# A change to a kernel

A Trainium2 kernel in raw Bass. Each change is traced through the code before it is run; then its result is given, and at the end why.

## The inputs

From the reference program:

~~~python
D_MODEL = 1024
BATCH = 1
SEQ = 2048
DEPTH = 1
CHUNK = 64
HEAD_DIM = 64
FOX_HEADS = 8
SWA_HEADS = 8
SWA_KV_HEADS = 2
WINDOW = 128
WINDOW_CHUNKS = WINDOW // CHUNK
Q_BLOCK = 128
FOX_WIDTH = FOX_HEADS * HEAD_DIM
SWA_WIDTH = SWA_HEADS * HEAD_DIM
SWA_KV_WIDTH = SWA_KV_HEADS * HEAD_DIM
SPLIT_SIZES = (FOX_WIDTH, FOX_WIDTH, FOX_WIDTH, FOX_HEADS, FOX_WIDTH,
               SWA_WIDTH, SWA_KV_WIDTH, SWA_KV_WIDTH, SWA_WIDTH,
               D_MODEL, D_MODEL)
D_IN = sum(SPLIT_SIZES)
EPS = 1e-6
NEG_INF = -1e30
kernel_name = "hybrid_fox_swa_gated_block"
_drawn_inputs = setup_inputs
def setup_inputs(seed: int = 0) -> dict:
    key = jax.random.key(seed)
    ks = jax.random.split(key, 16)
    f32 = jnp.float32
    nrm = lambda k, shape, s: jax.random.normal(k, shape, f32) * s
    return {
        "x": nrm(ks[0], (BATCH, SEQ, D_MODEL), 1.0),
        "c": nrm(ks[1], (BATCH, D_MODEL), 1.0),
        "w_ada": nrm(ks[2], (DEPTH, D_MODEL, 3 * D_MODEL), 0.5 * D_MODEL ** -0.5),
        "b_ada": nrm(ks[3], (DEPTH, 3 * D_MODEL), 0.01),
        "norm_g": 1.0 + nrm(ks[4], (DEPTH, D_MODEL), 0.02),
        "w_in": nrm(ks[5], (DEPTH, D_MODEL, D_IN), D_MODEL ** -0.5),
        "b_forget": jax.random.uniform(ks[6], (DEPTH, FOX_HEADS), f32, 1.0, 4.0),
        "fox_q_g": 1.0 + nrm(ks[7], (DEPTH, HEAD_DIM), 0.02),
        "fox_k_g": 1.0 + nrm(ks[8], (DEPTH, HEAD_DIM), 0.02),
        "w_o_fox": nrm(ks[9], (DEPTH, FOX_WIDTH, D_MODEL), FOX_WIDTH ** -0.5),
        "swa_q_g": 1.0 + nrm(ks[10], (DEPTH, HEAD_DIM), 0.02),
        "swa_k_g": 1.0 + nrm(ks[11], (DEPTH, HEAD_DIM), 0.02),
        "swa_sinks": nrm(ks[12], (DEPTH, SWA_HEADS), 0.5),
        "w_o_swa": nrm(ks[13], (DEPTH, SWA_WIDTH, D_MODEL), SWA_WIDTH ** -0.5),
        "w_out": nrm(ks[14], (DEPTH, D_MODEL, D_MODEL), D_MODEL ** -0.5),
    }
def setup_inputs(seed=0):
    import zlib
    import numpy as np
    out = dict(_drawn_inputs(seed))
    spreads = {}
    factors = {'b_ada': 8.0,
     'norm_g': 8.0,
     'fox_q_g': 8.0,
     'fox_k_g': 8.0,
     'swa_q_g': 8.0,
     'swa_k_g': 8.0,
     'swa_sinks': 8.0}
    for name, (base, spread) in spreads.items():
        noise = np.random.default_rng([zlib.crc32(name.encode()), seed]).standard_normal(out[name].shape)
        drawn = base * np.exp(spread * noise) if base else spread * noise
        out[name] = __import__('jax').numpy.asarray(drawn.astype(out[name].dtype))
    for name, factor in factors.items():
        out[name] = (out[name] * factor).astype(out[name].dtype)
    return out
~~~

## The kernel

This version passes the check below. Parts that the changes do not touch are left out, as marked.

~~~python
from contextlib import ExitStack
import math
import numpy as np
import concourse.bass as bass
from concourse import mybir
from concourse.alu_op_type import AluOpType as ALU
F32 = mybir.dt.float32
F32R = mybir.dt.float32r
BF16 = mybir.dt.bfloat16
ACT = mybir.ActivationFunctionType
AX = mybir.AxisListType
P = 128
D = 1024
S = 2048
# ... lines 15 to 17 left out
FOX_H, SWA_H, KV_H = 8, 8, 2
FW, SW, KW = FOX_H * HD, SWA_H * HD, KV_H * HD
CHUNK = 64
COLS = 512
# ... lines 22 to 33 left out
R_Q, R_K, R_QB, R_KB = 0, FW, 2 * FW, 2 * FW + SW
# ... lines 35 to 64 left out
def condition_and_norm(nc, io, keep, dram):
    ctx = ExitStack()
    sb = lambda name, shape, dt=F32: ctx.enter_context(nc.sbuf_tensor(name, shape, dt))
    sem = lambda name: ctx.enter_context(nc.semaphore(name))
# ... lines 69 to 81 left out
    with ctx:
# ... lines 83 to 101 left out
        one_done, ada_added, cols_done, cols_read, ab_ready = (sem("p_" + n) for n in ("one", "ada", "cols", "colsr", "ab"))
# ... lines 103 to 337 left out
def project(nc, io, keep, dram, early):
    ctx = ExitStack()
    sb = lambda name, shape, dt=F32: ctx.enter_context(nc.sbuf_tensor(name, shape, dt))
    sem = lambda name: ctx.enter_context(nc.semaphore(name))
# ... lines 342 to 353 left out
    with ctx:
# ... lines 355 to 415 left out
        def _(sp):
# ... lines 417 to 448 left out
            for t in range(TT):
                sp.wait_ge(st_dve, TT + t + 1)
                low, high = (dram["v"][t * P:(t + 1) * P, 0:FOX_H, half * HD:(half + 1) * HD] for half in range(2))
                by_head = lambda tile: tile[:].rearrange("p (h d) -> p h d", d=HD)
                sp.dma_start(high, by_head(st[t % ST])).then_inc(stored[t % ST], 16)
                sp.dma_start(low, by_head(qn[t % 2])).then_inc(vl_stored[t % 2], 16)
# ... lines 455 to 569 left out
        def _(act):
# ... lines 571 to 630 left out
            for b in range(NT):
                cols = slice(b * COLS, (b + 1) * COLS)
                act.wait_ge(mm_done, T_F + b + 1)
                steps.did(nc.scalar.activation(fu[b], bank[b % BANKS][0:FOX_H, :], ACT.Identity, bias=bf[:, 0:1]))
                steps.settle(nc.scalar.activation(fl[:, cols], bank[b % BANKS][0:FOX_H, :], ACT.Abs, bias=bf[:, 0:1]))
# ... lines 636 to 638 left out
            def gate_group(i, another):
                if not another:
                    early.tables(act)
                for t in range(TT):
# ... lines 643 to 649 left out
                    if not another and 0 <= t - FIRST < len(early.turns):
                        early.rows(act, t - FIRST)
# ... lines 652 to 655 left out
        def _(dve):
# ... lines 657 to 676 left out
            def normalise(g, t, heads, gain, copy_v):
                w, u = heads * HD, t % 2
                n = g * TT + t
                by_head = lambda ap: ap[:, 0:w].rearrange("p (h d) -> p h d", d=HD)
                dve.wait_ge(sq_done, n + 1)
                steps.settle(nc.vector.tensor_reduce(var[:, u, 0:heads], by_head(sq), AX.X, ALU.add))
# ... lines 683 to 693 left out
                nc.vector.tensor_tensor(by_head(qn[u]), by_head(bank[t % BANKS]),
# ... lines 695 to 697 left out
                nc.vector.tensor_tensor(by_head(qn[u]), by_head(qn[u]),
# ... lines 699 to 752 left out
                nc.vector.tensor_tensor(gacc[:, n * 512:(n + 1) * 512], gbank[n][0:1, :], gacc[:, n * 512:(n + 1) * 512],
                                        ALU.add).then_inc(g_acc, 1)
            dve.wait_ge(ln_done, 1)
            for b in range(NT):
                part = fl[:, b * COLS:(b + 1) * COLS]
                steps.settle(nc.vector.tensor_scalar(fu[b], fu[b], 0.0, None, ALU.min))
                steps.settle(nc.vector.tensor_tensor(fu[b], part, fu[b], ALU.subtract))
                steps.settle(nc.vector.tensor_tensor_scan(part, one[:].to_broadcast([FOX_H, COLS]), fu[b],
                                                          fl[:, b * COLS - 1:b * COLS] if b else 0.0,
                                                          ALU.mult, ALU.add))
                steps.settle(nc.vector.tensor_copy(fhi[b], part))
                nc.vector.tensor_tensor(flo[b], part, fu[b], ALU.subtract).then_inc(f_done, 1)
            with dve.Fori(0, N_G - 1) as i:
                split_low(i + (G_G + 1))
            dve.wait_ge(f_stored, 32 * NT)
            dve.wait_ge(w_split, RAW + KT * (G_G + N_G + W0))
            early.maxima(dve)
class Room:
    def __init__(self, nc, free):
        self.nc, self.free = nc, [list(gap) for gap in free]
    def __call__(self, name, shape, dt=F32, at=None):
        size = math.prod(shape[1:]) * 4
        size += -size % 32
        if at is None:
            gap = next(g for g in self.free if g[1] - g[0] >= size)
            at = gap[0]
            gap[0] += size
        return self.nc.alloc_sbuf_tensor_at(name, shape, dt, offset=at)
def attention(nc, io, keep, dram, outer):
    sem = lambda name: outer.enter_context(nc.semaphore(name))
    ident = keep["ident"]
    JB = 4
    QW = S // JB
    GH = SWA_H // KV_H
    WIN = 3 * CHUNK
    NB = FOX_H * JB
    slope = lambda h: 2.0 ** -(8.0 * (h + 1) / SWA_H)
    steps = []
    first, last, holder = {}, {}, {}
    unit = 0
    for i in range(NB):
        j = i % JB
        key_steps = [(x,) for x in range(JB * j + 1)] + [(JB * j + 1, JB * j + 3), (JB * j + 2,)]
        units = ((0, 1, 1, 2) if i >= JB else (0, 0, 0, 4))[j]
        cuts = [len(key_steps) * (m + 1) // (units + 1) for m in range(units)]
        first["f", i] = len(steps)
        for m, tiles in enumerate(key_steps):
            if m in cuts:
                holder["s", unit] = i
                first["s", unit] = len(steps)
                steps += [("s", unit, part) for part in (("A", "B") if unit >= 2 else ("A",))]
                last["s", unit] = len(steps) - 1
                unit += 1
            steps.append(("f", i, tiles))
        last["f", i] = len(steps) - 1
        holder["f", i] = i + 1
    values_read = {}
    for n, (kind, i, tiles) in enumerate(steps):
        if kind == "f":
            values_read.update({(i, x // JB): n + 1 for x in tiles})
    NS = len(steps)
    blocks = sorted(last, key=lambda b: last[b])
    NBLK = len(blocks)
    number = {b: e for e, b in enumerate(blocks)}
    ends = {last[b]: e for e, b in enumerate(blocks)}
    out_bank = lambda kind, i: (holder[kind, i] + 1) % 2
    before, user = {}, {}
    for b in sorted(first, key=lambda b: first[b]):
        before[b] = user.get(out_bank(*b))
        user[out_bank(*b)] = b
    def parts_of_step(n):
        kind, i, tiles = steps[n]
        parts, at = [], 0
        for x in tiles:
            w = (i % JB + 1) * QW - max(x * P, i % JB * QW)
            parts.append((x, slice(at, at + w), w))
            at += w
        return parts
    def shape_of(n):
        kind, i, x = steps[n]
# ... lines 833 to 842 stand in the diff
    timed = []
    for kind, starts in (("f", [(i, first["f", i]) for i in range(NB)]), ("s", [(t, first["s", 2 * t]) for t in range(TT)])):
        due = NS
        for i, start in reversed(starts):
            due = min(start - (TILE_LEAD if (kind, i) != ("s", 2) else 11), due)
            if (kind, i) == ("s", 0):
                due = TABLES_AT + 8.5
            timed.append((due + (ROW_LAG if start > 16 else 1), kind, i, None, None))
            if kind == "f":
                tiles = [(a, c) for a in range(JB) for c in range(i % JB + 1)]
            else:
                tiles = [(g, half) for g in range(KV_H) for half in range(2)]
            for a, c in reversed(tiles):
                timed.append((due, kind, i, a, c))
                due -= SPACING[kind] if (kind, i) != ("s", 0) else 0.5
    timed = [d[1:] for d in sorted(reversed(timed), key=lambda d: d[0])], sorted(d[0] for d in timed)
    NE = 3
    is_early = lambda it: it[0] == "f" and it[1] < NE
    turns_early, row_of = [], None
    for i in range(NE):
        tiles = [it for it in timed[0] if it[:2] == ("f", i) and it[2] is not None]
        for m in range(0, len(tiles), 2):
            turns_early.append(([row_of] if row_of and not m else []) + tiles[m:m + 2])
        row_of = ("f", i, None, None)
    turns_early.append([row_of])
    early_items = [it for turn in turns_early for it in turn]
    NU = len(early_items)
    later = [(it, due) for it, due in zip(*timed) if not is_early(it)]
    START = -AHEAD
    items = early_items + [it for it, due in later]
    at = [None] * NU + [max(math.floor(due), 1 + u // 2) for u, (it, due) in enumerate(later)]
    at_step = {n: [u for u, d in enumerate(at) if d == n] for n in range(START, NS)}
    early_turns = [[early_items.index(it) for it in turn] for turn in turns_early]
    item_no = {it: u for u, it in enumerate(items)}
    SETUP = min(u for u, it in enumerate(items) if it[0] == "s") - 1
    row_item = lambda kind, i: item_no[kind, i, None, None]
    mx_after = lambda kind, i: row_item(kind, i) + 1
    def when(due):
        table = {}
        for i, n in due:
            table.setdefault(max(n, START), []).append(i)
        return lambda n: table.get(n, ())
    row_step = lambda kind, i: at[row_item(kind, i)]
    k_due = when(((h, c), START + 6 + c if h < 2 else last["f", (h - 2) * JB + 3] - AHEAD + 1 + 3 * c) for h in range(1, FOX_H) for c in range(JB))
    q_due = when((i, START + 8 * (i - NE) if i < NQ else last["f", i - NQ] - AHEAD + 1) for i in range(NE, NB))
    v_due = when(((h, c), values_read[h * JB - 1, c]) for h in range(1, FOX_H) for c in range(JB))
    s_due = when((t, START + 4 + 6 * t if t < 2 else last["s", 2 * t - 3] + 1) for t in range(TT))
    z_due = when((e, START + 1 + e if e < NZ else last[blocks[e - NZ]] + 2) for e in range(NBLK))
    row_move = when(((kind, i), row_step(kind, i) + 1) for kind, m, n in (("f", NE, NB), ("s", 0, TT)) for i in range(m, n))
    place = lambda kind, i: (i // 8 * 2 + i % JB // 2, i % JB % 2) if kind == "f" else (i // 4, 2 + i // 2 % 2)
    members = [[e for e, b in enumerate(blocks) if place(*b)[0] == k] for k in range(8)]
    turns, free = [], START
    for units in members:
        turns.append(max(last[blocks[units[-1]]] + 5, free))
        free = turns[-1] + 24
    turns[-1] = NS + 1000
    LAST = len(turns) - 1
    sum_load = when(enumerate(turns))
    invert_at = when((k, n + 4) for k, n in enumerate(turns))
    inv_store = when((k, n + 5) for k, n in enumerate(turns))
    inv_load = when((k, n + 8) for k, n in enumerate(turns))
    scale_at = when(((k, m), n + 13 + 3 * m) for k, n in enumerate(turns) for m in range(4))
    TAIL = 2
    sb = Room(nc, ((keep["after_yT"], RAW_AT), (ST_AT, HOT_AT), (SMALL_AT + 2048, SPARE_AT), (TABLE_AT, SBUF_END)))
    places = lambda *at: iter(at + (None,) * 8)
    ka_at, kb_at, qa_at, qb_at = places(RAW_AT), places(HOT_AT), places(HOT_AT + 8192, HOT_AT + 12288, SMALL_AT), places(HOT_AT + 10240, SPARE_AT)
    maskr, identr, mask0 = sb("maskr", [P, P], F32R, TABLE_AT), sb("identr", [P, P], F32R, TABLE_AT + 512), sb("mask0", [P, P], F32, TABLE_AT + 1024)[:]
    rows_ = sb("shift_rows", [P, 4, P], F32R, TABLE_AT + 1536)
    part_max, nmax = sb("part_max", [P, TT, JB + 1], F32, TABLE_AT + 3584), sb("nmax", [P, 2, JB], F32, TABLE_AT + 3904)
    sb.free[-1][0] = TABLE_AT + 3936
    sb.free[1][0] += 4 * QW * NZ
    sb.free[-1][1] -= 128
    rooms = [nc.alloc_sbuf_tensor_at(f"w_o_early{k}", [P, 2, D], F32, offset=at) for k, at in enumerate((RAW_AT, HOT_AT))]
    keep["early_rows"] = [room[:, m, :] for room in rooms for m in range(2)]
    Ka, Kb = ([sb(f"{n}{k}", [P, S], F32R, next(at)) for k in range(2)] for n, at in (("Ka", ka_at), ("Kb", kb_at)))
# ... lines 918 to 924 stand in the diff
    sb.free[1][1] -= 8192
    pick, rs = sb("pick", [HD + 4, OUT], F32R)[:], sb("rs", [P, 32], F32, SBUF_END - 128)
    biasM = sb("biasM", [P, SWA_H, WIN], F32R)
    biasA, biasB = sb("biasA", [P, SWA_H, P], F32R), sb("biasB", [P, SWA_H, CHUNK], F32R)
    QBa, QBb = ([sb(f"{n}{k}", [P, SWA_H, P], F32R) for k in range(2)] for n in ("QBa", "QBb"))
    KBa, KBb = ([sb(f"{n}{k}", [P, KV_H, WIN], F32R) for k in range(2)] for n in ("KBa", "KBb"))
    VA = [sb(f"VA{k}", [P, KV_H, VW], F32R) for k in range(2)]
    VB = [sb(f"VB{k}", [P, KV_H, VW], F32R) for k in range(2)]
    sinks, sinks_neg = sb("sinks", [P, SWA_H]), sb("sinks_neg", [P, SWA_H])
    top, shift = sb("top", [P, 2, SWA_H]), sb("shift", [P, 2, 2, SWA_H])
    frow = [rows_[32 * k:32 * k + JB, 0:2, :] for k in range(NF)]
    srow = [rows_[32 * k:32 * k + 2 * SWA_H, 2:4, :] for k in range(2)]
    bank_m = []
    room = R.rearrange("p m n -> p (m n)")
    dist = [(room[:, 0:WIN], room[:, WIN:2 * WIN]), (room[:, 2 * WIN:2 * WIN + P], room[:, 2 * WIN + P:2 * WIN + 2 * P]),
            (room[0:HD, 4 * WIN:4 * WIN + CHUNK], room[0:HD, 4 * WIN + CHUNK:4 * WIN + 2 * CHUNK])]
    k_in, kb_in, s_in = ([sem(f"a_{n}{k}") for k in range(2)] for n in ("k", "kb", "s"))
    q_in, z_in = [sem(f"a_q{k}") for k in range(NQ)], [sem(f"a_z{k}") for k in range(NZ)]
    v_in, sum_out = [sem(f"a_v{k}") for k in range(JB)], [sem(f"a_so{k}") for k in range(NZ)]
    sinks_in, inv_out, r_in = (sem("a_" + n) for n in ("sinks", "invo", "r"))
    init, ready, dist_ready, bias_ready = (sem("a_" + n) for n in ("init", "ready", "dist", "bias"))
    scored, exp_done, cast_done, low_done, pv_done = (sem("a_" + n) for n in ("sc", "exp", "cast", "low", "pv"))
    mx_done, mx_read, nmax_done = (sem("a_" + n) for n in ("mx", "mxr", "nmax"))
    cleared, sink_added, sink_exp = sem("a_clr"), sem("a_sadd"), sem("a_sexp")
    y_done, sum_copied, inverted, scaled, dve_steps = (sem("a_" + n) for n in ("y", "sumc", "inv", "scl", "dve"))
    s_total = lambda t: 16 * sum((5 if x == 0 else 6) + 4 * (x < t) for x in range(t % 2, t + 1, 2))
    s_off = lambda t: 0 if t else CHUNK
    def load_k(sp, h, c):
        u, rows, cols = h % 2, slice(R_K + h * HD, R_K + (h + 1) * HD), slice(c * QW, (c + 1) * QW)
        if h >= 2 and c == 0:
            sp.wait_ge(scored, last["f", (h - 2) * JB + 3] + 1)
        sp.dma_start(Ka[u][0:HD, cols].bitcast(F32), dram["qk"][rows, 1, cols]).then_inc(k_in[u], 16)
        if c == 0:
            if h < 2:
                sp.wait_ge(cleared, (1, NQ + 2)[h])
            sp.dma_start(Ka[u][HD:HD + 2, :].bitcast(F32), dram["f"][h]).then_inc(k_in[u], 16)
    def load_k_pairs(sp, h, c):
        u, rows, cols = h % 2, slice(R_K + h * HD, R_K + (h + 1) * HD), slice(c * QW, (c + 1) * QW)
        sp.dma_start(Kb[u][:, cols].bitcast(F32), dram["qk"][rows, :, cols].rearrange("d s n -> (d s) n")).then_inc(kb_in[u], 16)
    def load_q(sp, i, which=(0, 1)):
        h, j, u = i // JB, i % JB, i % NQ
        rows, cols = slice(R_Q + h * HD, R_Q + (h + 1) * HD), slice(j * QW, (j + 1) * QW)
        if i >= NQ:
            sp.wait_ge(scored, last["f", i - NQ] + 1)
        for side in which:
            if side == 0:
                sp.dma_start(Qa[u][0:HD, :].bitcast(F32), dram["qk"][rows, 0, cols]).then_inc(q_in[u], 16)
            else:
                sp.dma_start(Qb[u][:].bitcast(F32), dram["qk"][rows, :, cols].rearrange("d s n -> (d s) n")).then_inc(q_in[u], 16)
    def load_v(sp, h, c):
        if h:
            sp.wait_ge(pv_done, values_read[h * JB - 1, c])
        rows = slice(c * QW, (c + 1) * QW)
        sp.dma_start(V[:, c * JB:(c + 1) * JB, 0:P].bitcast(F32), dram["v"][rows, h, :].rearrange("(t p) n -> p t n", p=P)
                     ).then_inc(v_in[c], 16)
    def row_max(pe, u):
        kind, i, a, c = items[u]
        if u >= NMX:
            pe.wait_ge(mx_read, u - NMX + 1)
        bank = bank_m[u % NMX]
        if a is None and kind == "f":
            pe.wait_ge(nmax_done, i + 1)
            nc.tensor.transpose(bank[0:JB, 0:P], nmax[:, i % 2, :], ident[:]).then_inc(mx_done, 1)
        elif a is None:
            pe.wait_ge(sink_exp, i + 1)
            nc.tensor.transpose(bank[0:2 * SWA_H, 0:P], shift[:, i % 2].rearrange("p a h -> p (a h)"), ident[:]).then_inc(mx_done, 1)
        elif kind == "f":
            h, j = i // JB, i % JB
            if a == 0 and c == 0:
                pe.wait_ge(q_in[i % NQ], 64 * (i // NQ) + (16 if i == NE - 1 else 32))
                if j == 0:
                    pe.wait_ge(k_in[h % 2], 16 * (JB + 1) * (h // 2 + 1))
                if i < NQ:
                    pe.wait_ge(cleared, NE + 1 if i < NE else NQ + 1)
            w = min(QW, (JB * j + a + 1) * P - c * QW)
            nc.tensor.matmul(bank[:, 0:w], Qa[i % NQ][0:HD + 2, a * P:(a + 1) * P], Ka[h % 2][0:HD + 2, c * QW:c * QW + w],
                             start=True, stop=True).then_inc(mx_done, 1)
        else:
            if a == 0 and c == 0:
                pe.wait_ge(s_in[i % 2], s_total(i))
# ... lines 1005 to 1013 left out
    def move_row(act, kind, i):
        act.wait_ge(mx_read, mx_after(kind, i))
        if kind == "f":
            for s in range(2):
                act.dma_start(Qa[i % NQ][HD + 2 + s:HD + 3 + s, :].rearrange("o (t n) -> o t n", n=P).bitcast(F32),
                              frow[i % NF][:, s, :].bitcast(F32)).then_inc(q_in[i % NQ], 16)
# ... lines 1020 to 1025 left out
    def take(dve, st, u):
# ... lines 1027 to 1030 left out
        bank = bank_m[u % NMX]
        if a is None:
            row, rows = (frow[i % NF], JB) if kind == "f" else (srow[i % 2], 2 * SWA_H)
            st.settle(nc.vector.tensor_copy(row[:, 0, :], bank[0:rows, 0:P]))
            nc.vector.tensor_tensor(row[:, 1, :], bank[0:rows, 0:P], row[:, 0, :].bitcast(F32), ALU.subtract).then_inc(mx_read, 1)
        elif kind == "f":
            j, t = i % JB, i % JB * JB + a
            w = min(QW, (t + 1) * P - c * QW)
# ... lines 1039 to 1062 left out
    def load_sums(sp, k):
        for e in members[k][-NZ:]:
            sp.wait_ge(sum_out[e % NZ], 16 * (e // NZ + 1))
# ... lines 1066 to 1068 left out
    def load_inverses(sp, k):
        sp.wait_ge(inv_out, 16 * (k + 1))
        for half in range(2):
            sp.dma_start(R[half * HD:(half + 1) * HD, :, :],
                         dram["inv"][k, :, half].unsqueeze(0).to_broadcast([HD, 4, QW])).then_inc(r_in, 16)
# ... lines 1074 to 1079 left out
    def scale(dve, k, m):
# ... lines 1081 to 1083 left out
        if m < 2:
            j = k % 2 * 2 + m
            y, r = yT[:, k // 2, j * QW:(j + 1) * QW], R[:, m, :]
# ... lines 1087 to 1108 left out
    class Early:
# ... lines 1110 to 1120 left out
        def ones(self, pool):
            pool.memset(V[:, :, P:P + 1].bitcast(F32), 1.0).then_inc(ready, 1)
# ... lines 1123 to 1139 left out
                take(dve, early_steps, u)
        def multiply(self, pe, turn):
            for u in early_turns[turn]:
                row_max(pe, u)
        def rows(self, act, turn):
            for u in early_turns[turn]:
                kind, i, a, c = items[u]
                if a is None:
                    move_row(act, kind, i)
    def stage():
        ctx = ExitStack()
        yT = keep["yT"]
        with ctx:
            bank_s = [ctx.enter_context(nc.psum_tensor(f"sc{k}", [P, QW], F32)) for k in range(NSC)]
            bank_m[:] = [ctx.enter_context(nc.psum_tensor(f"mx{k}", [P, QW], F32)) for k in range(NMX)]
            bank_o = [ctx.enter_context(nc.psum_tensor(f"ot{k}", [P, QW], F32)) for k in range(2)]
            block = ctx.enter_context(nc.Block())
            @block.sync
            def _(sp):
                def load_s(t):
                    u, off, tok = t % 2, s_off(t), slice(t * P, (t + 1) * P)
                    if t >= 2:
                        sp.wait_ge(pv_done, last["s", 2 * t - 3] + 1)
                    q = dram["qk"][R_QB:R_QB + SW, :, tok].rearrange("(h d) s n -> s d h n", d=HD)
                    q_pairs = dram["qk"][R_QB:R_QB + SW, :, tok].rearrange("(h d) s n -> (d s) h n", d=HD)
                    k = dram["qk"][R_KB:R_KB + KW, :, t * P - CHUNK + off:(t + 1) * P]
                    for tile, source in ((QBa[u][0:HD], q[0]), (QBb[u][:], q_pairs),
                                         (KBa[u][0:HD, :, off:], k.rearrange("(g d) s n -> s d g n", d=HD)[1]),
                                         (KBb[u][:, :, off:], k.rearrange("(g d) s n -> (d s) g n", d=HD))):
                        sp.dma_start(tile.bitcast(F32), source).then_inc(s_in[u], 16)
                    sp.dma_start(VA[u][:, :, 0:P].bitcast(F32), dram["v"][tok, FOX_H:, :]).then_inc(s_in[u], 16)
                    if t:
                        sp.dma_start(VB[u][0:HD, :, 0:P].bitcast(F32), dram["v"][t * P - CHUNK:t * P, FOX_H:, :]).then_inc(s_in[u], 16)
                def load_z(e):
                    kind, i = blocks[e]
                    if e >= NZ:
                        sp.wait_ge(y_done, e - NZ + 1)
                    if kind == "f":
                        source = dram["z"][i // JB * HD:(i // JB + 1) * HD, i % JB * QW:(i % JB + 1) * QW]
                        tile = Z[e % NZ][0:HD, :]
                    else:
                        t, g = i // 2, i % 2
                        source = dram["z"][FW + g * GH * HD:FW + (g + 1) * GH * HD, t * P:(t + 1) * P].rearrange("(h d) n -> d h n", d=HD)
                        tile = Z[e % NZ][0:HD, :].rearrange("d (h n) -> d h n", n=P)
                    sp.dma_start(tile, source).then_inc(z_in[e % NZ], 16)
                for n in range(START, NS + TAIL):
                    if n == START + 1:
                        load_q(sp, NE - 1, (1,))
                    if n == last["f", (FOX_H - 1) * JB - 1] + 2:
                        load_weights(sp)
                    if n == START + 3:
                        sp.dma_start(sinks[:], io["swa_sinks"].to_broadcast([P, SWA_H])).then_inc(sinks_in, 16)
                    for h, c in k_due(n):
                        load_k(sp, h, c)
                    for i in q_due(n):
                        load_q(sp, i)
                    for h, c in k_due(n):
                        load_k_pairs(sp, h, c)
                    for h, c in v_due(n):
                        load_v(sp, h, c)
                    for t in s_due(n):
                        load_s(t)
                    for e in z_due(n):
                        load_z(e)
                    for k in sum_load(n):
                        load_sums(sp, k)
                    for k in inv_load(n):
                        load_inverses(sp, k)
                    for k in inv_store(n):
                        store_inverses(sp, k)
            @block.gpsimd
            def _(pool):
                as_int = lambda t: t.bitcast(mybir.dt.int32)
                pool.iota(as_int(dist[0][0]), pattern=[[-1, WIN]], base=CHUNK, channel_multiplier=1).then_inc(init, 1)
                pool.iota(as_int(dist[1][0]), pattern=[[1, P]], base=0, channel_multiplier=-1).then_inc(init, 1)
                pool.iota(as_int(dist[2][0]), pattern=[[1, CHUNK]], base=CHUNK, channel_multiplier=-1).then_inc(init, 1)
                for k in range(2):
                    pool.memset(VA[k][:, :, P:P + 1].bitcast(F32), 1.0).then_inc(ready, 1)
                    pool.memset(VB[k][0:HD, :, P:P + 1].bitcast(F32), 1.0).then_inc(ready, 1)
                for n in range(NS):
# ... lines 1220 to 1228 stand in the diff
                def score(n):
                    kind, i, x = steps[n]
                    if n >= NSC:
                        pe.wait_ge(exp_done, n - NSC + 1)
                    bank = bank_s[n % NSC]
                    if n == 0:
                        pe.wait_ge(bias_ready, 2)
                        pe.wait_ge(ready, 1)
                    if n == first["s", 0]:
                        pe.wait_ge(ready, READY)
                    if kind == "f":
                        h, j, u = i // JB, i % JB, i % NQ
                        if x == (0,):
                            pe.wait_ge(q_in[u], 64 * (i // NQ + 1))
                            if j == 0:
                                pe.wait_ge(kb_in[h % 2], 16 * JB * (h // 2 + 1))
                        for x, cols, w in parts_of_step(n):
                            keys, q = slice(x * P, (x + 1) * P), slice(QW - w, QW)
                            diagonal, final = x >= j * JB, cols.stop == shape_of(n)[1]
                            nc.tensor.matmul(bank[:, cols], Ka[h % 2][:, keys], Qa[u][:, q], start=cols.start == 0, stop=False)
                            mm = nc.tensor.matmul(bank[:, cols], Kb[h % 2][:, keys], Qb[u][:, q], start=False, stop=final and not diagonal)
                            if diagonal:
                                mm = nc.tensor.matmul(bank[:, cols.start:cols.start + P], maskr[:], identr[:], start=False, stop=final)
                    else:
                        t, g = i // 2, i % 2
                        if x == "A" and g == 0:
                            pe.wait_ge(s_in[t % 2], s_total(t) + 64)
                        heads = slice(g * GH, (g + 1) * GH)
                        rows, width, keys = (P, P, slice(CHUNK, WIN)) if x == "A" else (HD, CHUNK, slice(0, CHUNK))
                        out = bank[0:rows, 0:GH * width].rearrange("p (h n) -> p h n", n=width)
                        nc.tensor.matmul(out, KBa[t % 2][0:HD + 2, g, keys], QBa[t % 2][0:HD + 2, heads, 0:width], start=True, stop=False)
                        nc.tensor.matmul(out, KBb[t % 2][:, g, keys], QBb[t % 2][:, heads, 0:width], start=False, stop=False)
                        mm = nc.tensor.matmul(out, identr[:, 0:rows], (biasA if x == "A" else biasB)[:, heads, :], start=False, stop=True)
                    mm.then_inc(scored, 1)
                def gather(n):
                    kind, i, x = steps[n]
                    out = bank_o[out_bank(kind, i)]
                    opening, closing = n == first[kind, i], n == last[kind, i]
                    if opening and before[kind, i]:
                        pe.wait_ge(y_done, number[before[kind, i]] + 1)
                        pe.wait_ge(sum_copied, number[before[kind, i]] + 1)
                    rows, w = shape_of(n)
                    if kind == "f":
# ... lines 1272 to 1278 stand in the diff
                        width = P if x == "A" else CHUNK
# ... lines 1280 to 1286 stand in the diff
                    for values, part, high, low in reads:
                        nc.tensor.matmul(part(slice(0, OUT)), values[:, HD:HD + OUT], high, start=opening and kind == "f", stop=False)
                        nc.tensor.matmul(part(slice(0, HD)), values[:, 0:HD], high, start=False, stop=False)
                    pe.wait_ge(low_done, n + 1)
                    for values, part, high, low in reads:
                        mm = nc.tensor.matmul(part(slice(0, OUT)), values[:, HD:HD + OUT], low, start=False, stop=closing)
                    mm.then_inc(pv_done, 1)
                for n in range(START, NS):
                    for u in at_step[n]:
                        row_max(pe, u)
                    if 0 <= n + AHEAD < NS:
                        score(n + AHEAD)
                    if n >= 0:
                        gather(n)
            @block.scalar
            def _(act):
                def tables(turn):
                    for m in range(turn * 3 * SWA_H // TABLE_TURNS, (turn + 1) * 3 * SWA_H // TABLE_TURNS):
                        k, h = m // SWA_H, m % SWA_H
                        act.wait_ge(dist_ready, k + 1)
                        nc.scalar.activation((biasM, biasA, biasB[0:HD])[k][:, h, :], dist[k][0], ACT.Copy, scale=-slope(h)).then_inc(bias_ready, 1)
                def exp(n):
                    rows, w = shape_of(n)
                    act.wait_ge(scored, n + 1)
                    if n >= NP:
                        act.wait_ge(low_done, n - NP + 1)
                    nc.scalar.activation(PT[n % NP][0:rows, 0:w], bank_s[n % NSC][0:rows, 0:w], ACT.Exp).then_inc(exp_done, 1)
                def cast(n):
                    rows, w = shape_of(n)
                    act.wait_ge(exp_done, n + 1)
                    if n >= NPH:
                        act.wait_ge(pv_done, n - NPH + 1)
                    nc.scalar.activation(Ph[n % NPH][0:rows, 0:w], PT[n % NP][0:rows, 0:w], ACT.Copy).then_inc(cast_done, 1)
                def copy_sums(e):
                    act.wait_ge(pv_done, last[blocks[e]] + 1)
                    if e >= NZ:
                        act.wait_ge(sum_out[e % NZ], 16 * (e // NZ))
                    nc.scalar.activation(sums[e % NZ], bank_o[out_bank(*blocks[e])][HD:HD + 1, :], ACT.Copy).then_inc(sum_copied, 1)
                    act.wait_ge(sum_copied, e + 1)
                    kind, i = blocks[e]
                    k, m = place(kind, i)
                    if kind == "f":
                        act.dma_start(dram["sums"][k, m, i // JB % 2:i // JB % 2 + 1], sums[e % NZ]).then_inc(sum_out[e % NZ], 16)
                    else:
                        act.dma_start(dram["sums"][k, m, :, i % 2 * 2 * P:(i % 2 + 1) * 2 * P].rearrange("s (a n) -> a s n", n=P),
                                      sums[e % NZ].rearrange("o (a s n) -> o a s n", s=2, n=P)).then_inc(sum_out[e % NZ], 16)
                for n in range(START, NS + 1):
                    if 0 <= n - TABLES_AT < TABLE_TURNS:
                        tables(n - TABLES_AT)
                    for kind, i in row_move(n):
                        move_row(act, kind, i)
                    for u in at_step.get(n, ()):
                        kind, i, a, c = items[u]
                        if kind == "s" and (a, c) == (KV_H - 1, 1):
                            act.wait_ge(sink_added, i + 1)
                            nc.scalar.activation(shift[:, i % 2, 1], shift[:, i % 2, 1], ACT.Exp).then_inc(sink_exp, 1)
                    if 0 <= n + AHEAD < NS:
                        exp(n + AHEAD)
                        cast(n + AHEAD)
                    if n - 1 in ends:
                        copy_sums(ends[n - 1])
            @block.vector
            def _(dve):
                st = early_steps
                st.eng = dve
                def clear_queries():
                    for k in range(NE, NQ):
                        st.settle(nc.vector.memset(Qa[k][HD:P, :].bitcast(F32), 0.0))
                        nc.vector.memset(Qa[k][HD:HD + 2, :].bitcast(F32), 1.0).then_inc(cleared, 1)
                def distances(k, blanks):
                    dve.wait_ge(init, 3 + k)
                    d, m = dist[k]
                    st.settle(nc.vector.tensor_copy(d, d.bitcast(mybir.dt.int32)))
                    st.settle(nc.vector.tensor_scalar(m, d, -1.0, None, ALU.mult))
                    st.settle(nc.vector.tensor_tensor(d, d, m, ALU.max))
                    for r, c in blanks:
                        st.settle(nc.vector.memset(d[r, c], -NEG * 2.0 ** 8))
                    dve.sem_inc(dist_ready, 1)
                def clear_keys():
                    nc.vector.memset(Ka[1][HD:P, :].bitcast(F32), 1.0).then_inc(cleared, 1)
# ... lines 1367 to 1382 left out
                def out_of(e):
                    kind, i = blocks[e]
                    if kind == "f":
                        h, j = i // JB, i % JB
                        return (yT[h % 2 * HD:h % 2 * HD + HD, h // 2, j * QW:(j + 1) * QW],)
# ... lines 1388 to 1393 left out
                def collect(e):
                    dve.wait_ge(z_in[e % NZ], 16 * (e // NZ + 1))
                    dve.wait_ge(pv_done, last[blocks[e]] + 1)
                    for out, y, z in zip(out_of(e), parts_of(e, bank_o[out_bank(*blocks[e])][0:HD, :]), parts_of(e, Z[e % NZ][0:HD, :])):
# ... lines 1398 to 1431 left out
def merge(nc, io, keep, dram, finish):
    ctx = ExitStack()
    sb = Room(nc, ((keep["after_yT"], RAW_AT), (ST_AT, HOT_AT), (HOT_AT + 16384, SBUF_END)))
    sem = lambda name: ctx.enter_context(nc.semaphore(name))
# ... lines 1436 to 1578 left out
def output(nc, io, keep, dram, out):
    ctx = ExitStack()
    sb = Room(nc, ((keep["after_yT"], RAW_AT), (ST_AT + 16384, HOT_AT + 16384)))
    sem = lambda name: ctx.enter_context(nc.semaphore(name))
# ... lines 1583 to 1724 left out
~~~

## The check

Each version is built for the chip and then run in the instruction-level simulator with its race detector on. The run must end, and the outputs must be finite and agree with the reference within bounds. A version can fail by a data race, a semaphore race, a deadlock, NaN or inf, wrong values, a read of memory that it has not written, or a refusal by the build. The simulator fills memory that was never written with NaN and refuses most reads of bytes that still belong to an earlier tile.

## Change 1, to the kernel above

~~~diff
--- before.py
+++ after.py
@@ -833,10 +833,10 @@
         if kind == "f":
             return P, sum(w for x, cols, w in parts_of_step(n))
         return (P, GH * P) if x == "A" else (HD, GH * CHUNK)
-    NSC, NMX, NP, NPH = 3, 3, 4, 4
+    NSC, NMX, NP, NPH, NPL = 3, 3, 4, 5, 4
     VW, OUT = 2 * HD + 4, HD + 1
-    NQ, NF, NZ = 5, 4, 3
-    AHEAD = 3
+    NQ, NF, NZ = 5, 4, 2
+    AHEAD = 4
     READY = 13
     TILE_LEAD, ROW_LAG, SPACING = 16, 3, {"f": 1.05, "s": 1.5}
     TABLES_AT, TABLE_TURNS = 4, 6
@@ -918,7 +918,7 @@
     Qa, Qb = ([sb(f"{n}{k}", [P, QW], F32R, next(at)) for k in range(NQ)] for n, at in (("Qa", qa_at), ("Qb", qb_at)))
     V = sb("V", [P, TT, VW], F32R, SPARE_AT + 2048)
     PT = [sb(f"PT{k}", [P, QW]) for k in range(NP)]
-    Ph, Pl = ([sb(f"{n}{k}", [P, QW], F32R) for k in range(NPH)] for n in ("Ph", "Pl"))
+    Ph, Pl = ([sb(f"{n}{k}", [P, QW], F32R) for k in range(m)] for n, m in (("Ph", NPH), ("Pl", NPL)))
     Z = [sb(f"Z{k}", [P, QW], F32, ST_AT + 4 * QW * k) for k in range(NZ)]
     sums = [Z[k][96:97, :] for k in range(NZ)]
     R = sb("R", [P, 4, QW], F32, HOT_AT - 8192)
@@ -1220,9 +1220,9 @@
                     rows, w = shape_of(n)
                     pool.wait_ge(exp_done, n + 1)
                     pool.wait_ge(cast_done, n + 1)
-                    if n >= NPH:
-                        pool.wait_ge(pv_done, n - NPH + 1)
-                    pool.tensor_tensor(Pl[n % NPH][0:rows, 0:w], PT[n % NP][0:rows, 0:w], Ph[n % NPH][0:rows, 0:w].bitcast(F32),
+                    if n >= NPL:
+                        pool.wait_ge(pv_done, n - NPL + 1)
+                    pool.tensor_tensor(Pl[n % NPL][0:rows, 0:w], PT[n % NP][0:rows, 0:w], Ph[n % NPH][0:rows, 0:w].bitcast(F32),
                                        ALU.subtract).then_inc(low_done, 1)
             @block.tensor
             def _(pe):
@@ -1272,7 +1272,7 @@
                         h, j = i // JB, i % JB
                         if x[0] % JB == 0 and x[0] >= j * JB:
                             pe.wait_ge(v_in[x[0] // JB], 16 * (h + 1))
-                        reads = [(V[:, x, :], lambda r, w=w: out[r, QW - w:QW], Ph[n % NPH][:, cols], Pl[n % NPH][:, cols])
+                        reads = [(V[:, x, :], lambda r, w=w: out[r, QW - w:QW], Ph[n % NPH][:, cols], Pl[n % NPL][:, cols])
                                  for x, cols, w in parts_of_step(n)]
                     else:
                         t, g = i // 2, i % 2
@@ -1280,7 +1280,7 @@
                         by_head = lambda ap: ap.rearrange("p (h n) -> p h n", n=width)
                         reads = [((VA if x == "A" else VB)[t % 2][:, g, :],
                                   lambda r: out[r, :].rearrange("p (h n) -> p h n", n=P)[:, :, 0:width],
-                                  by_head(Ph[n % NPH][:, 0:w]), by_head(Pl[n % NPH][:, 0:w]))]
+                                  by_head(Ph[n % NPH][:, 0:w]), by_head(Pl[n % NPL][:, 0:w]))]
                         if opening:
                             nc.tensor.matmul(reads[0][1](slice(0, OUT)), pick, QBa[t % 2][0:HD + 4, g * GH:(g + 1) * GH, :], start=True, stop=False)
                     pe.wait_ge(cast_done, n + 1)
~~~

### Trace

1. The hunks, in order.
 - Hunk 1: `NPH` 4 to 5, new `NPL = 4`, `NZ` 3 to 2, `AHEAD` 3 to 4. It touches `Ph`, `Z`, `sums`, `z_in`, `sum_out`, `START` and every table built from `START`, `AHEAD` or `NZ`.
 - Hunk 2: `Ph` gets 5 tiles and `Pl` 4.
 - Hunk 3: the gpsimd low part uses `NPL` for its `pv_done` wait and its `Pl` slot.
 - Hunks 4 and 5: both `gather` branches index `Pl` by `NPL`.

2. Numbers. Head 0 has 3, 7, 11 and 15 key steps for f0 to f3, so f0 is steps 0-2, f1 3-9, f2 10-20. f3 starts at 21 with cuts 3, 6, 9, 12: s0 at 24, s1 at 28, s2 at 32-33, s3 at 37-38, and f3 ends at 41. `NS` = 288 + 62 = 350. `START` = -4.

3. Score banks: does a lead of 4 over `NSC` = 3 banks overwrite an unread bank? `score(m)` waits `exp_done >= m - 2`, so exp(m-3), the last reader of bank m%3, is complete. score(3) at iteration -1 needs exp(0), which ACT issues at -4. score(349) at 345 waits for 347. The lead is throttled, not unsafe. PSUM stays 3 + 3 + 2 = 8 banks.

4. Slots. `exp(m)` writes `PT[m % 4]` after `low_done >= m - 3`, so low(m-4) is done, and low itself waited for `cast_done`; both readers are closed. `cast(m)` writes `Ph[m % 5]` after `pv_done >= m - 4`, so gather(m-5) has finished; gather waited `low_done`, which covers gpsimd's read of the same slot. cast(5) waits for 1 and reuses slot 0. low(m) writes `Pl[m % 4]` after `pv_done >= m - 3`, gather(m-4). At m = 100: `Ph[0]`, `Pl[0]`, `PT[0]`; gather(100) reads `Ph[0]` and `Pl[0]`. A remaining `Pl[n % NPH]` would misindex, but all three uses of `Pl` are changed.

5. Deadlock in steady state? ACT iteration n does exp(n+4), which needs low(n), which needs cast(n) (ACT iteration n-4) and gather(n-4). cast(n+4) needs gather(n-1). PE reaches gather(n-1) after score(n+3), which needs exp(n), also from ACT iteration n-4. No cycle. With `NPH` still 4, cast(n+4) would need gather(n) and copy_sums would sit behind it; the fifth `Ph` keeps the old relation `pv_done >= n`.

6. Opening gathers wait `sum_copied` of the earlier block in that bank. copy_sums of a block ending at L is ACT iteration L+1, after exp(L+5) and cast(L+5). Could this need the waiting gather? score(L+5) is issued at PE iteration L+1, before gather(L+1), and cast(L+5) needs only gather(L). The earliest possible opener is gather(L+1), so even the tight case closes. For s1 ending at 28 and s2 opening at 32, there is slack.

7. ACT side waits. The sink exponential at step n waits `sink_added`, fed by PE's `row_max` at iteration n; PE needs casts up to n-1, long issued. s0: tiles end at 12.5, row item at 15.5 gives step 15, `move_row` at 16. score(24) is now at PE iteration 20. t=1: row 19, move 20, score(32) at 28. t=2: due 37, row 40, move 41, score(48) at 44, one less than before but still later. f3: due 5, row near 9, move near 10, score(21) at 17. Each row is issued before its score, and `q_in`/`s_in` waits cover DMA completion.

8. Early rows: f0 to f2 are early items. score(3), f1's first, now falls at iteration -1 and waits `q_in[1] >= 64`; its row does not come from the attention loop. f2's `Qb` comes at `START + 1` = -3, and score(10) is at 6. Fine.

9. `score(24)` also waits `ready >= 13` at iteration 20 instead of 21. Some of the DVE increments are in lines left out, so their place relative to gather(20) is not visible. The s0 row work at steps 12-15 already precedes it.

10. SP order. `load_q` at last-3 and `load_k` at last-3 wait `scored >= last + 1`, and score(last) is PE iteration last-4. So the wait is met by work from an earlier iteration. f4's q moves to 4, k of head 1 to 2..5, s load t=1 to 6; none waits for something SP issues later. `load_k` of head 1 waits `cleared >= 7`; DVE's order for it is left out, but the increments shown need no later SP load.

11. `Z` with two slots. `load_z(e)` waits `y_done >= e - 1`, so collect(e-2) has finished reading slot e%2. z_due: e=0,1 at -3,-2; e=2 at last of f0 + 2 = 4, needed by f2 ending at 20; e=3 at 11, needed by s0 at 24. The pairs (step last+2, `y_done` of that block) are the same as before up to block 60, so SP gains only the wait for block 61. Last: e=63 loads after block 61 (s30), before f31 ends at 349. Adjacent tight case: s3 ends 38, f3 41, f4 44; f4's z is issued at 40. No stall cycle among the `Z` loads, since load_z(e) precedes load_z(e+1).

12. `sums` row 96: `copy_sums(e)` waits `sum_out[e % 2] >= 16*(e//2)`, so the earlier DMA out of it has landed. One DMA per semaphore is in flight, so no two increments can meet one wait; the Trainium skill's DMA page warns of exactly that sharing of a semaphore. Z's rows 0-63 stay apart from row 96.

13. Does `members[k][-NZ:]` with 2 still cover all members? If e is the last, copy_sums(e) was preceded by waits for e-2 and (through e-1) e-3, hence everything up to e-2. Only e-1 and e can be open; if e-1 is a member it is in the last two. Both are waited by residue. Covered.

14. Space: `Z` frees 2048 bytes at the head of gap 1 and `Ph` takes 2048 more. Net zero; first-fit spill from gap 0 depends on constants left out. If the sequence reaches gap 1 during these tiles, every later tile keeps its address. The fixed addresses (`R`, `V`, `KV` tiles) do not move. `Ph` is allocated as F32R and written by ACT, and gpsimd's operands are all SBUF: legal.

15. Weighing. No printed wait fails to cover a reuse. The riskiest access is exp/score running four ahead over three banks, closed by `pe.wait_ge(exp_done, n - NSC + 1)`; next is `Ph` reuse, closed by `act.wait_ge(pv_done, n - NPH + 1)`. What remains is unseen: DVE's order for `ready`, and the placement. The forecast is a pass.

Verdict before the run: it passes the check (chance of passing: 85 in 100).

### Result

The version passed the check.

## Why change 1 passed

A near version deadlocked:

~~~text
DeadlockException: Deadlock detected!
simulate(): machine quiescent with 44 timeline(s) still parked — deadlock:
  core 0 I-13987: parked on SemWait { wait: SyncWait { sync_type: semaphore, id: 167, ant_name: Some("a_sc"), wait_mode: sem_ge_imm, wait_value: Some(40), wait_reg: None }, receive_overhead_ns: 4 }
  core 0 I-16549: parked on SemWait { wait: SyncWait { sync_type: semaphore, id: 172, ant_name: Some("a_mx"), wait_mode: sem_ge_imm, wait_value: Some(83), wait_reg: None }, receive_overhead_ns: 7 }
[cut]
~~~

From that version to this one (the hunks that bear on the fault; 3 others are left out):

~~~diff
--- before.py
+++ after.py
@@ -834,7 +834,7 @@
             return P, sum(w for x, cols, w in parts_of_step(n))
         return (P, GH * P) if x == "A" else (HD, GH * CHUNK)
-    NSC, NMX, NP, NPH = 3, 3, 4, 5
+    NSC, NMX, NP, NPH, NPL = 3, 3, 4, 5, 4
     VW, OUT = 2 * HD + 4, HD + 1
-    NQ, NF, NZ = 4, 4, 3
+    NQ, NF, NZ = 5, 4, 2
     AHEAD = 4
     READY = 13
@@ -1221,7 +1221,7 @@
                     pool.wait_ge(exp_done, n + 1)
                     pool.wait_ge(cast_done, n + 1)
-                    if n >= NPH:
-                        pool.wait_ge(pv_done, n - NPH + 1)
-                    pool.tensor_tensor(Pl[n % NPH][0:rows, 0:w], PT[n % NP][0:rows, 0:w], Ph[n % NPH][0:rows, 0:w].bitcast(F32),
+                    if n >= NPL:
+                        pool.wait_ge(pv_done, n - NPL + 1)
+                    pool.tensor_tensor(Pl[n % NPL][0:rows, 0:w], PT[n % NP][0:rows, 0:w], Ph[n % NPH][0:rows, 0:w].bitcast(F32),
                                        ALU.subtract).then_inc(low_done, 1)
             @block.tensor
~~~

The easiest break is a circular wait between query loading and the row-maximum pass. `row_max` for a block's first tile waits on `q_in[i % NQ]`, and `load_q` first waits `scored` for `last["f", i - NQ] + 1`.

Block f7 starts at step 67. Its sixteen tiles run back from 51 by 1.05, so the first is due at 35.25, PE iteration 35. It is item 82.

In the near version `NQ` is 4. The f7 load waits for f3's last step, 41, so `scored` must reach 42. At iteration 35 PE calls `row_max` before `score(39)`, with only 39 scores issued. SP waits for PE and PE waits for SP. The message fits: `a_sc` at 40 is likely exp(39), and `a_mx` at 83 is likely DVE's `take` of item 82.

`NQ, NF, NZ = 5, 4, 2` keeps the fifth query slot. The f7 load then waits for f2, `scored >= 21`, which score(20) meets at PE iteration 16. The near version gave up that slot while holding five `Ph` and five `Pl` tiles; here `NZ` and `NPL` are smaller instead. `Pl` reuse stays ordered by `pool.wait_ge(pv_done, n - NPL + 1)`. The deciding rule is in the code: a wait must not depend on work its own engine issues later.

On a chip. No chip run of this version is shown, and a pass in the simulator leaves that open.

The trace in hindsight. The outcome was right, but the deciding cycle was not traced. Step 10 compared `load_q` with the scores and with SP's own order, not with the earlier `row_max` that needs the load; steps 7 and 8 did not make that comparison either. Steps 3 to 6 and 11 to 13 close the other slot reuses and their numbers recount correctly.

Step 14 is false in "The fixed addresses (`R`, `V`, `KV` tiles) do not move" as far as keys go: `Ka[1]` and `Kb[1]` draw `None` and are placed first-fit, and `VA`, `VB`, `KBa` and `KBb` carry no address at all.

Step 7 is false in "row item at 15.5 gives step 15, `move_row` at 16". That row is number 30 (counted from 0) of `later`, so `max(math.floor(due), 1 + u // 2)` gives step 16 and its move comes at 17, still before `score(24)` at 20. Step 9's "steps 12-15" is off too: the s0 items stand at steps 11 to 16.

Step 9 (`ready`), step 10 (`cleared`) and step 14 (gap sizes) rested on left-out lines. The pass settles them for the simulator.

To carry over. When a change alters a look-ahead or a ring depth such as `AHEAD` or `NQ`, find the earliest consumer of each reloaded slot, here `row_max` well before `score`, and check that the reload's wait is met by work its engine issues before that consumer.
